# A change to a kernel

A Trainium2 kernel in raw Bass. Each change is traced through the code before it is run; then its result is given, and at the end why.

## The inputs

From the reference program:

~~~python
D_MODEL = 1024
BATCH = 1
SEQ = 256
DEPTH = 2
N_HEADS = 16
HEAD_DIM = D_MODEL // N_HEADS
ROPE_THETA = 10000.0
N_MIXERS = 2
DN_ALPHA = (2 * DEPTH) ** 0.25
DN_BETA = (8 * DEPTH) ** -0.25
LN_EPS = 1e-5
NEG = -1e30
FORCE = 1e9
NSA_KV_GROUPS = 4
NSA_HPG = N_HEADS // NSA_KV_GROUPS
NSA_KV_DIM = NSA_KV_GROUPS * HEAD_DIM
NSA_CMP_LEN = 32
NSA_CMP_STRIDE = 16
NSA_CMP_HIDDEN = 256
NSA_SEL_BLOCK = 64
NSA_SEL_TOPN = 16
NSA_WINDOW = 512
NSA_QB = 64
NSA_IN_DIM = D_MODEL + 6 * NSA_KV_DIM + 3 * N_HEADS
MOBA_BLOCK = 256
MOBA_TOPK = 3
MOBA_QB = 16
MOBA_IN_DIM = 3 * D_MODEL
N_EXPERTS = 16
N_GROUPS = 4
EXPERTS_PER_GROUP = N_EXPERTS // N_GROUPS
TOP_K = 2
D_EXPERT = 512
N_NSA_LAYERS = (DEPTH + 1) // 2
N_MOBA_LAYERS = DEPTH // 2
kernel_name = 'nsa_moba_interleaved_grouped_moe_deepnorm'
~~~

The reference program's inputs, by name, type and shape:

~~~text
x: float32 [1, 256, 1024]
nsa_w_in: float32 [1, 1024, 2608]
nsa_w_out: float32 [1, 1024, 1024]
nsa_cmp_k_w1: float32 [1, 2048, 256]
nsa_cmp_k_w2: float32 [1, 256, 64]
nsa_cmp_v_w1: float32 [1, 2048, 256]
nsa_cmp_v_w2: float32 [1, 256, 64]
nsa_cmp_k_pos: float32 [1, 32, 64]
nsa_cmp_v_pos: float32 [1, 32, 64]
moba_w_in: float32 [1, 1024, 3072]
moba_w_out: float32 [1, 1024, 1024]
router_w: float32 [1024, 16]
router_bias: float32 [16]
moe_w_gate: float32 [2, 16, 1024, 512]
moe_w_up: float32 [2, 16, 1024, 512]
moe_w_down: float32 [2, 16, 512, 1024]
ln_g: float32 [2, 2, 1024]
ln_b: float32 [2, 2, 1024]
~~~

## The kernel

This version passes the check below. Parts that the changes do not touch are left out, as marked.

~~~python
from collections import namedtuple
from contextlib import ExitStack
import numpy as np
import concourse.bass as bass
from concourse import mybir
F32 = mybir.dt.float32
F32R = mybir.dt.float32r
BF16 = mybir.dt.bfloat16
I32 = mybir.dt.int32
ALU = mybir.AluOpType
ACT = mybir.ActivationFunctionType
AX = mybir.AxisListType
P = 128
D, S = 1024, 256
T = S // P
KJ = D // P
H, DH = 16, 64
G, HPG = 4, 4
UNIT = 512
# ... lines 20 to 22 left out
CL, CS = 32, 16
NC = (S - CL) // CS + 1
CH = 256
E, EG = 16, 4
# ... lines 27 to 29 left out
SLOTS = 64
ROUNDS = S // SLOTS
WBUF = 3
SLOT = 8
DUOS = PAIRS // 2
CONST = {}
# ... lines 36 to 42 left out
def constants():
    c = np.zeros((P, NCONST), np.float32)
    def put(name, a):
        at, n = CONST[name]
# ... lines 47 to 77 left out
def build(nc, x, consts, w_in0, w_out0, cmp_kw1, cmp_kw2, cmp_vw1, cmp_vw2, cmp_kpos, cmp_vpos,
          w_in1, w_out1, router_w, router_b, w_gate, w_up, w_down, ln_g, ln_b, out):
    ctx = ExitStack()
    with ctx:
# ... lines 82 to 86 left out
        wh = sb("wh", [P, WBUF, UNIT], F32R)
        wl = sb("wl", [P, WBUF, UNIT], F32R)
        cst = sb("cst", [P, NCONST])
        X = sb("X", [P, T, D])
        xh = sb("xh", [P, KJ, S], F32R)
        xl = sb("xl", [P, KJ, S], F32R)
# ... lines 93 to 95 left out
        R5 = sb("R5", [P, 3 * D])
        R6 = sb("R6", [P, 3 * D])
        small = sb("small", [P, 832])
        rw = sb("rw", [P, KJ, E])
# ... lines 100 to 102 left out
        over = sb("over", [1, 2], I32)
        ps = ctx.enter_context(nc.psum_tensor("ps", [P, 8, 512], F32))
        def const(name):
            at, n = CONST[name]
            return cst[:, at:at + n]
        ident = const("ident")
        used = [0]
        def tiny(n):
            used[0] += n
# ... lines 112 to 118 stand in the diff
        stage = [R6[:, n * UNIT:(n + 1) * UNIT] for n in range(2)]
        rope_b = [R6[:, (2 + n) * UNIT:(3 + n) * UNIT] for n in range(2)]
        Pb = [R5[:, n * 768:(n + 1) * 768] for n in range(3)]
        PTb = [R6[:, n * 768:(n + 1) * 768].rearrange("p (a k) -> p a k", a=2) for n in range(2)]
        wgt = R5[:, 2048:2432].rearrange("p (j c) -> p j c", j=KJ)
        lnw = R5[:, 0:2 * D].rearrange("p (w c) -> p w c", w=2)
        stat_kv = [R5[:, n * 1024:(n + 1) * 1024].rearrange("p (m g n) -> p m g n", m=CL // 2, g=G) for n in range(2)]
# ... lines 126 to 140 left out
        Pm = wh[:, 0].rearrange("p (a e c) -> p a e c", a=T, e=4)
# ... lines 142 to 144 left out
        gates = tiny(T * 3 * H).rearrange("p (a h) -> p a h", a=T)
# ... lines 146 to 148 left out
        coef = tiny(12).rearrange("p (b t a) -> p b t a", b=3, t=T)
# ... lines 150 to 154 left out
        rb = tiny(E)
        sc = tiny(T * E).rearrange("p (a e) -> p a e", a=T)
        bs = tiny(T * E).rearrange("p (a e) -> p a e", a=T)
        cg = tiny(T * E * EG)
        ch = tiny(T * E * EG)
        rank = tiny(T * E)
        sel2 = tiny(T * E)
        gs = tiny(T * EG)
        gsel = tiny(T * EG)
        sel = tiny(T * E).rearrange("p (a e) -> p a e", a=T)
        wsum = tiny(T)
        pos = tiny(T * E).rearrange("p (a e) -> p a e", a=T)
        gate = tiny(T * E).rearrange("p (a e) -> p a e", a=T)
# ... lines 168 to 170 left out
        x_in, ident_in, c_in, s_in = sem("x_in"), sem("ident_in"), sem("c_in"), sem("s_in")
        landed = [[sem(f"landed{s}_{h}") for h in range(2)] for s in range(SLOT)]
        w_hi, w_lo, w_used = sem("w_hi"), sem("w_lo"), sem("w_used")
        cmpw_used = sem("cmpw_used")
        bconst = sem("bconst")
        out_done = sem("out_done")
# ... lines 177 to 187 stand in the diff
        LN = namedtuple("LN", "stats rstd x_ready")
# ... lines 189 to 197 stand in the diff
        XD = namedtuple("XD", "w " + " ".join(RD._fields) + " shift")
        spare = [XD(*(sem(f"{n}_more{l}") for n in XD._fields)) for l in range(2)]
        NSA_COLS = [1024, 1536, 2048, 0, 512]
        ROPE0 = [2, 0]
        ROPED = [8, 8]
        LAST = [11, 12]
        U0 = [0, 7]
        OUT = [5, 6, 13, 14]
        STREAM = ([("unit", 0), ("unit", 1), ("unit", 2), ("cmp", 0), ("cmp", 1), ("unit", 3), ("unit", 4), ("unit", 5),
                   ("unit", 6)] + [("moe", n) for n in range(6 * PAIRS)] + [("unit", u) for u in range(7, 15)]
                  + [("moe", 6 * PAIRS + n) for n in range(6 * PAIRS)])
        AT = {what: c for c, what in enumerate(STREAM)}
        def in_slot(what):
            return ring[:, AT[what] % SLOT]
        def landing(what, h):
            c = AT[what]
            n = sum(1 for b in range(c % SLOT, c + 1, SLOT) if h == 0 or STREAM[b][0] != "moe")
            return landed[c % SLOT][h], 16 * n
        def wait_consumed(eng, what):
            kind, n = what
            if kind == "cmp":
                eng.wait_ge(cmpw_used, 1)
# ... lines 220 to 244 stand in the diff
            return min(n + 1, 6) + (n >= 10) if l == 0 else max(0, n + 1 - 8)
        ITEMS = [[(jq, br, 2 * (br - 1) + jq // 4, [256 * (br - 1) + 64 * (2 * (jq // 4) + a) for a in range(2)])
                  for jq in range(H // 2) for br in (1, 2)],
                 [(j, 1, j, [128 * j + 64 * a for a in range(2)]) for j in range(H // 2)]]
        BRANCHES = [2, 1]
        block = ctx.enter_context(nc.Block())
        @block.sync
        def _(sp):
            def unit_src(u):
                if u < 5:
                    return w_in0[:, NSA_COLS[u]:NSA_COLS[u] + UNIT]
                if u < 7:
                    return w_out0[:, (u - 5) * UNIT:(u - 4) * UNIT]
                if u < 13:
                    return w_in1[:, (u - 7) * UNIT:(u - 6) * UNIT]
# ... lines 260 to 263 left out
            def load_unit(u):
                what = ("unit", u)
                slot_free(what)
                for h in range(2):
                    sp.dma_start(in_slot(what).rearrange("p (j n) -> p j n", j=KJ)[:, 4 * h:4 * h + 4],
                                 unit_src(u).rearrange("(j p) n -> p j n", p=P)[:, 4 * h:4 * h + 4]
                                 ).then_inc(landing(what, h)[0], 16)
            def load_cmp(s, w):
                what = ("cmp", s)
                slot_free(what)
                for h in range(2):
                    m = slice(8 * h, 8 * h + 8)
                    sp.dma_start(in_slot(what).rearrange("p (m n) -> p m n", m=CL // 2)[:, m],
                                 w.rearrange("(m p) n -> p m n", p=P)[:, m]).then_inc(landing(what, h)[0], 16)
# ... lines 278 to 282 left out
            def load_expert(n):
# ... lines 284 to 287 left out
                sp.dma_start(in_slot(what), expert_src(l, 2 * i + k % 2, k // 2)).then_inc(landing(what, 0)[0], 16)
# ... lines 289 to 292 left out
            def spare_rounds(rd, l):
                with sp.Fori(0, ROUNDS - 1) as rho:
                    with sp.Fori(0, PAIRS) as i:
                        experts = [sp.snap(2 * i), sp.snap(2 * i + 1)]
                        sp.wait_ge(rd.gathered, sp.snap(2 * i + 2 * PAIRS * rho + 1))
# ... lines 298 to 302 left out
            sp.dma_start(X[:, :, :], x.rearrange("(a p) c -> p a c", p=P)).then_inc(x_in, 16)
# ... lines 304 to 310 left out
            sp.dma_start(rw[:, :, :], router_w.rearrange("(j p) n -> p j n", p=P)).then_inc(s_in, 16)
            sp.dma_start(rb, router_b.to_broadcast([P, E])).then_inc(s_in, 16)
# ... lines 313 to 318 left out
            for l in range(2):
                B, C = base[l], rbase[l]
# ... lines 321 to 343 left out
        def bc(ap, axis, n):
            ap = ap.unsqueeze(axis)
            shape = list(ap.shape)
            shape[axis] = n
            return ap.to_broadcast(shape)
# ... lines 349 to 351 left out
        def _(pe):
            mm, tp = nc.tensor.matmul, nc.tensor.transpose
# ... lines 354 to 360 left out
            def project(l, i):
                B = base[l]
# ... lines 363 to 368 left out
                for j in range(KJ):
                    c = chunk(U0[l] + i, j)
                    pe.wait_ge(w_lo, c + 1)
                    for a in range(T):
                        to, tok = ps[:, (n + a) % 4, :], slice(a * P, (a + 1) * P)
# ... lines 374 to 380 left out
            def transpose_roped(l, r):
                B = base[l]
# ... lines 383 to 392 left out
            def scores(l, m):
                B = base[l]
                jq, br, jk, _ = ITEMS[l][m]
# ... lines 396 to 405 left out
                for t in range(T):
                    at, n = t * P, (t + 1) * P
# ... lines 408 to 411 left out
            def transpose_probs(l, m):
                B = base[l]
                pe.wait_ge(L.scaled, B.scaled + m + 1)
                if m >= 1:
                    pe.wait_ge(L.pt_sb, B.pt_sb + 2 * m)
                for a in range(2):
                    for b in range(3):
                        at = 384 * a + b * P
                        last = tp(ps[:, 4 + a, b * P:(b + 1) * P], Pb[m % 3][:, at:at + P], ident)
                last.then_inc(L.pt, 1)
            def times_v(l, m):
                B = base[l]
                jq, br, _, cols = ITEMS[l][m]
                nb = BRANCHES[l]
                pe.wait_ge(L.pt_sb, B.pt_sb + 2 * m + 2)
                if m % nb == 0 and jq >= 2:
                    pe.wait_ge(L.ot_sb, B.ot_sb + jq - 1)
# ... lines 429 to 432 left out
                pt = PTb[m % 2]
# ... lines 434 to 443 left out
                last.then_inc(L.pv, 1)
            def compressed_scores():
                pe.wait_ge(kct_sb, 1)
                pe.wait_ge(v_blocks, 1)
                for a in range(2):
                    mm(ps[:, 6 + a, 0:T * P], identb[:, :], bc(cmaskb[:, :, :], 2, H // 2), start=True, stop=False,
                       skip_group_check=True)
                for t in range(T):
                    for jq in range(H // 2):
                        for a in range(2):
                            h, g = slice(64 * a, 64 * a + 64), 2 * (jq // 4) + a
                            at = t * P + jq * CS
# ... lines 456 to 458 left out
            def compressed_probs_transposed():
                pe.wait_ge(c_scaled, 1)
                for u in range(2):
                    for t in range(T):
                        at = (t * 2 + u) * P
                        last = tp(ps[:, 7, u * S + t * P:u * S + (t + 1) * P], Pc[:, at:at + P], ident)
                last.then_inc(c_t, 1)
            def attention(l):
                n = len(ITEMS[l])
                for m in range(n + 3):
                    if m < n:
                        scores(l, m)
                    elif m < n + T:
                        pe.wait_ge(L.exp, base[l].exp + m - 1)
# ... lines 473 to 479 stand in the diff
                        transpose_probs(l, m - 2)
                    if l == 0 and m == 3:
# ... lines 482 to 525 stand in the diff
                        for k in range(2):
                            last = mm(ps[:, bank, at * n:(at + 1) * n], Xp[k][:, a, j, :],
                                      Pm[:, a].rearrange("p e c -> p (e c)")[:, 0:n],
                                      start=(a == 0 and k == 0), stop=(a == T - 1 and k == 1))
                last.then_inc(rd.gathered, 1)
            def to_hidden(to, xe, at, slots, done, parts=()):
                for j in range(KJ):
                    if j % 2 == 0 and parts:
                        pe.wait_ge(*parts[j // 2])
                    for e in range(2):
                        last = mm(ps[64 * e:64 * e + 64, to, :], xe[:, j, at + 64 * e:at + 64 * e + 64],
                                  slots[e][:, j * UNIT:(j + 1) * UNIT], start=(j == 0), stop=(j == KJ - 1))
# ... lines 538 to 546 left out
            def from_hidden(rd, slots, order):
                for k, w in order:
                    for e in range(2):
                        at = (2 * k + w) * UNIT
                        last = mm(ps[64 * e:64 * e + 64, 2 + w, :], hT[:, k, 64 * e:64 * e + 64], slots[e][:, at:at + UNIT],
# ... lines 552 to 554 left out
            def combine(rd, b, counts):
                for w in range(2):
                    pe.wait_ge(rd.y_lo, counts[w])
                    for a in range(T):
                        for k in range(2):
                            last = mm(ps[:, 4 + 2 * a + w, :], PmT[:, b, a, :], Yp[k][w],
                                      start=False, stop=(k == 1), skip_group_check=True)
                        last.then_inc(rd.comb, 1)
            def experts(l):
# ... lines 564 to 570 stand in the diff
                    slots = [in_slot(c) for c in chunks]
                    more = i // 2 + 1 < DUOS
                    part = 2 * (i % 2)
                    for w, done in ((0, rd.gate_done), (1, rd.up_done)):
                        for e in range(2):
                            pe.wait_ge(*landing(chunks[2 * w + e], 0))
# ... lines 577 to 586 left out
                    if i == 0:
                        pe.wait_ge(R.over, rbase[l].over + 1)
# ... lines 589 to 593 left out
                    if more:
                        pe.wait_ge(rd.onehot, g + 2)
# ... lines 596 to 598 left out
                    for e in range(2):
                        pe.wait_ge(*landing(chunks[4 + e], 0))
# ... lines 601 to 606 left out
            def spare_round(rd, rho):
                with pe.Fori(0, PAIRS) as i:
                    n1 = pe.snap(i + PAIRS * rho + 1)
                    pe.wait_ge(rd.onehot, n1)
# ... lines 611 to 626 left out
            for l in range(2):
                B, C = base[l], rbase[l]
                for a in range(T):
                    transpose_tile(a, L.xt, 2 * a, (lambda w: pe.wait_ge(x_in, 16)) if l == 0 else
                                   (lambda w: pe.wait_ge(N.x_ready, ready(1, a, w))))
                pe.wait_ge(L.xt_sb, B.xt_sb + 4)
                project(l, 0)
                project(l, 1)
                if l == 0:
# ... lines 636 to 647 left out
                    for w in range(2):
                        for h in range(2):
                            pe.wait_ge(*landing(("cmp", w), h))
# ... lines 651 to 666 left out
                    pe.wait_ge(w_lo, GATES + 1)
# ... lines 668 to 673 left out
                    last.then_inc(L.proj, 1)
                    pe.wait_ge(hgt_sb, 3)
                    pe.wait_ge(s_in, 112)
                    for k in range(2):
                        mm(ps[0:64, 6, 0:DH], hgT[:, k, 0:64], w2[:, 0, k, :], start=(k == 0), stop=(k == 1))
                    for u in range(2):
                        for k in range(2):
                            last = mm(ps[:, 6, (1 + u) * DH:(2 + u) * DH], vcols[:, k, u],
# ... lines 682 to 684 left out
                    transpose_roped(0, 7)
                    pe.wait_ge(kc_add, 1)
                    tp(ps[:, 7, 256:320], kcr[0:64, :], ident[0:64, 0:64]).then_inc(kct, 1)
                else:
                    for r in range(0, 8, 2):
                        transpose_roped(1, r)
# ... lines 691 to 716 stand in the diff
                most = pe.value_load(over[0:1, 0:1], min_val=0, max_val=S)
                with pe.If(most > SLOTS):
                    with pe.Fori(0, ROUNDS - 1) as rho:
                        spare_round(spare[l], rho)
        @block.scalar
        def _(act):
            copy = nc.scalar.copy
            def transposed(dst, a, signal, at, done):
                act.wait_ge(signal, at + 2 * a + 1)
                copy(dst[:, 0:4, a * P:(a + 1) * P], ps[:, 4 + 2 * a, :].rearrange("p (j t) -> p j t", j=4)).then_inc(done, 1)
            def split_hi(u, j):
                c = chunk(u, j)
                if j % 4 == 0:
# ... lines 730 to 735 stand in the diff
                a = r % 2
                if l == 0 and r < 4:
                    dst, n = kT[:, 2 * (r // 2):2 * (r // 2) + 2, a * P:(a + 1) * P], 2
                elif l == 0:
                    dst, n = qT[:, 4 * (r // 2 - 2):4 * (r // 2 - 1), a * P:(a + 1) * P], 4
                else:
                    d = qT if r < 4 else kT
                    dst, n = d[:, 4 * (r // 2 % 2):4 * (r // 2 % 2) + 4, a * P:(a + 1) * P], 4
                copy(dst, ps[:, 4 + r % 2, 0:n * P].rearrange("p (b t) -> p b t", b=n)).then_inc(L.tr_copied, 1)
            def copy_rows(rd, xe, bank, js, n):
                copy(xe[:, js.start:js.stop, 0:n], ps[:, bank, :].rearrange("p (j c) -> p j c", c=n)).then_inc(rd.xa, 1)
# ... lines 747 to 750 left out
            def experts(l):
                rd, g0 = main, DUOS * l
                for part in (1, 3):
                    act.wait_ge(rd.gathered, 4 * g0 + part + 1)
                    copy_rows(rd, XeT[0], part, range(2 * part, 2 * part + 2), 4 * SLOTS)
                for i in range(PAIRS):
# ... lines 757 to 764 left out
                    if i // 2 + 1 < DUOS:
                        part = 2 * (i % 2) + 1
                        act.wait_ge(rd.gathered, 4 * g + 4 + part + 1)
                        copy_rows(rd, XeT[(i // 2 + 1) % 2], 1, range(2 * part, 2 * part + 2), 4 * SLOTS)
            def spare_round(rd, rho):
                with act.Fori(0, PAIRS) as i:
                    n1 = act.snap(i + PAIRS * rho + 1)
                    act.wait_ge(rd.gathered, 2 * n1)
# ... lines 773 to 780 left out
            for l in range(2):
                B, C = base[l], rbase[l]
                for n in range(4):
                    act.wait_ge(L.xt, B.xt + n + 1)
                    a, w = divmod(n, 2)
                    copy(xh[:, 4 * w:4 * w + 4, a * P:(a + 1) * P], ps[:, n, :].rearrange("p (j t) -> p j t", j=4)
                         ).then_inc(L.xh, 1)
                if l == 0:
                    for i in range(5):
                        for j in range(KJ):
                            split_hi(i, j)
                            if i == 1 and j in (1, 3):
                                n = j // 2
                                act.wait_ge(L.proj, B.proj + n + 1)
                                copy(raw[:, n], bc(ps[:, n, :].rearrange("p (g c) -> p g c", g=2 * G), 2, 2)).then_inc(L.copied, 1)
# ... lines 796 to 798 left out
                            if i in (2, 3) and j in (4, 7):
                                n = 2 * (i - 1) + j // 7
                                act.wait_ge(L.proj, B.proj + n + 1)
                                act.wait_ge(L.rope_mul, n - 1)
                                c = 256 * (n // 2 - 1)
                                copy(V[0][:, n % 2, c:c + 256], ps[:, n % 4, 256:512]).then_inc(L.copied, 1)
                            if i in (3, 4) and j in (1, 2):
                                tr_copy(0, 2 * (i - 3) + j - 1)
                    wait_buffer(act, GATES)
                    act.wait_ge(s_in, 112)
                    copy(wh[:, GATES % WBUF, 0:KJ * 3 * H], wgt[:, :, :].rearrange("p j c -> p (j c)")).then_inc(w_hi, 1)
# ... lines 810 to 812 left out
                    copy(hgT, ps[:, 7, 0:2 * P].rearrange("p (k c) -> p k c", k=2)[:, :, 0:64]).then_inc(hgt_sb, 1)
                    for k in range(2):
                        copy(vcols[:, k].rearrange("p u (i c) -> p u i c", i=4),
                             bc(ps[:, 7, k * P + 64:(k + 1) * P].rearrange("p (u c) -> p u c", u=2), 2, 4)).then_inc(hgt_sb, 1)
                    act.wait_ge(L.proj, B.proj + 11)
                    nc.scalar.activation(gates, ps[:, 2, 0:128].rearrange("p (a h) -> p a h", a=T)[:, :, 0:3 * H],
                                         ACT.Sigmoid).then_inc(L.copied, 1)
# ... lines 820 to 822 left out
                    copy(kcT, ps[:, 7, 256:320]).then_inc(kct_sb, 1)
                else:
                    def values(c):
                        act.wait_ge(L.proj, B.proj + 9 + c)
                        copy(V[1][:, c % 2, (c // 2) * UNIT:(c // 2 + 1) * UNIT], ps[:, c % 4, :]).then_inc(L.copied, 1)
# ... lines 828 to 837 left out
                for m in range(n + 2):
                    if m < n:
                        act.wait_ge(L.mx, B.mx + m + 1)
                        if m >= 3:
                            act.wait_ge(L.pt, B.pt + m - 2)
                        for t in range(T):
                            for a in range(2):
                                c, w = t * P, (t + 1) * P
                                to = Pb[m % 3][:, 384 * a + c:384 * a + c + w]
                                last = nc.scalar.activation(to, ps[:, 2 * (m % 2) + a, c:c + w], ACT.Exp,
                                                            bias=nmax[:, m % 2, t, a:a + 1],
                                                            accum_out=sums[:, m % 3, t, a:a + 1])
                        last.then_inc(L.exp, 1)
                    if l == 0 and m == 1:
                        act.wait_ge(c_less, 1)
                        nc.scalar.activation(Pc, Pc, ACT.Exp).then_inc(c_exp, 1)
# ... lines 854 to 859 stand in the diff
                    copy(Xp[0][:, a, :, c], X[:, a].rearrange("p (c j) -> p j c", j=KJ)[:, :, c]).then_inc(R.xp, 1)
                for a in range(T):
# ... lines 862 to 869 stand in the diff
                with act.If(most > SLOTS):
                    act.wait_ge(main.comb, 2 * T * PAIRS * (l + 1))
                    with act.Fori(0, ROUNDS - 1) as rho:
                        spare_round(spare[l], rho)
                        act.wait_ge(spare[l].comb, 2 * T * PAIRS * (rho + 1))
                        act.sem_inc(round_over, 1)
        @block.gpsimd
        def _(pool):
            tt = nc.gpsimd.tensor_tensor
            steps = [0]
            def step(ins):
                steps[0] += 1
                ins.then_inc(pool_step, 1)
                pool.wait_ge(pool_step, steps[0])
            def weigh(rd, e0, n):
                return tt(GP[:, :, 0:n], Pm[:, :, 0:n], bc(gate[:, :, e0], 3, SLOTS), ALU.mult).then_inc(rd.gp, 1)
            def experts(l):
                rd = main
                for g in range(DUOS):
                    n = DUOS * l + g
                    pool.wait_ge(rd.onehot, n + 1)
# ... lines 891 to 893 left out
            def spare_round(rd, rho):
                with pool.Fori(0, PAIRS) as i:
                    pool.wait_ge(rd.onehot, pool.snap(i + PAIRS * rho + 1))
# ... lines 897 to 901 left out
            for l in range(2):
                B, C = base[l], rbase[l]
                for r in range(8):
                    pool.wait_ge(L.rope_mul, B.rope_mul + r + 1)
                    n = 256 if l == 0 and r < 4 else UNIT
                    tt(stage[r % 2][:, 0:n], stage[r % 2][:, 0:n], rope_b[r % 2][:, 0:n], ALU.add).then_inc(L.roped, 1)
                    if l == 0 and r == 7:
                        pool.wait_ge(kc_rope, 1)
                        n = 64
                        tt(kcr[0:n, :].rearrange("p (u c) -> p u c", u=2), bc(kca[0:n, :], 1, 2), bc(kcb[0:n, :], 1, 2),
                           ALU.add).then_inc(kc_add, 1)
                for m in range(len(ITEMS[l])):
                    pool.wait_ge(L.coef, B.coef + m + 1)
# ... lines 915 to 917 left out
                    tt(p3[:, :, P:3 * P], p3[:, :, P:3 * P], bc(c[:, 1], 2, 2 * P), ALU.mult).then_inc(L.scaled, 1)
                for k in (2 * l, 2 * l + 1):
                    for t in range(T):
                        pool.wait_ge(N.stats, k * T + t + 1)
                        tt(rstd[:, t:t + 1], ve[:, t:t + 1], half[:, t:t + 1], ALU.pow).then_inc(N.rstd, 1)
                        if k == 2 * l:
                            for w in range(2):
                                c = slice(64 * w, 64 * w + 64)
                                pool.wait_ge(R.xp, C.xp + 2 * t + w + 1)
                                tt(Xp[1][:, t, :, c], X[:, t].rearrange("p (c j) -> p j c", j=KJ)[:, :, c],
                                   Xp[0][:, t, :, c], ALU.subtract).then_inc(R.xl, 1)
                    if k == 2 * l:
                        pool.wait_ge(R.table, C.table + 1)
                        experts(l)
                        pool.wait_ge(R.over, C.over + 1)
                        most = pool.value_load(over[0:1, 0:1], min_val=0, max_val=S)
                        with pool.If(most > SLOTS):
                            pool.wait_ge(main.comb, 2 * T * PAIRS * (l + 1))
# ... lines 936 to 940 left out
        def _(dve):
            tt, ts, copy = nc.vector.tensor_tensor, nc.vector.tensor_scalar, nc.vector.tensor_copy
            stt = nc.vector.scalar_tensor_tensor
            steps = [0]
            def step(ins):
                steps[0] += 1
                ins.then_inc(dve_step, 1)
                dve.wait_ge(dve_step, steps[0])
# ... lines 949 to 963 left out
            def split_lo(u, j):
                c = chunk(u, j)
                dve.wait_ge(w_hi, c + 1)
                tt(wl[:, c % WBUF], in_slot(("unit", u))[:, j * UNIT:(j + 1) * UNIT], wh[:, c % WBUF], ALU.subtract).then_inc(w_lo, 1)
# ... lines 968 to 979 left out
            def rope(l, r):
                B = base[l]
# ... lines 982 to 990 left out
                src, to, to_b = ps[:, n % 4, 0:nh * DH], stage[r % 2][:, 0:nh * DH], rope_b[r % 2][:, 0:nh * DH]
                if l == 0 and nh == 8:
                    src = src.rearrange("p (a i c) -> p a i c", a=2, i=4)
                    to, to_b = (v.rearrange("p (i a c) -> p a i c", a=2, i=4) for v in (to, to_b))
                else:
                    src, to, to_b = (v.rearrange("p (h c) -> p h c", h=nh) for v in (src, to, to_b))
# ... lines 997 to 1005 left out
            def attention_max(l, m):
                B = base[l]
# ... lines 1008 to 1020 left out
            def compressed_scale():
# ... lines 1022 to 1029 left out
                tt(p3, p3, bc(csum, 2, CS), ALU.mult).then_inc(c_scaled, 1)
            def compressed_copy():
                dve.wait_ge(c_t, 1)
                copy(PTc, ps[:, 7, :].rearrange("p (u t) -> p u t", u=2)).then_inc(c_t_sb, 1)
            def coefficients(l, m):
                B = base[l]
                jq, br, _, _ = ITEMS[l][m]
                dve.wait_ge(L.exp, B.exp + m + 1)
                if m >= 3:
                    dve.wait_ge(L.scaled, B.scaled + m - 2)
# ... lines 1040 to 1046 left out
                last.then_inc(L.coef, 1)
            def half_stats(t, w, bank, signal, n):
                dve.wait_ge(signal, n)
                return nc.vector.bn_stats(bst[:, t, w, :], ps[:, bank + w, :])
            def layer_norm(k, t, bank, ln_in, ln_n):
                step(nc.vector.bn_aggr(mv[:, t], bst[:, t].rearrange("p w s -> p (w s)")))
                ts(ve[:, t:t + 1], mv[:, t, 1:2], EPS, None, ALU.add).then_inc(N.stats, 1)
                dve.wait_ge(ln_in, ln_n)
                for w in range(2):
                    c = slice(w * UNIT, (w + 1) * UNIT)
                    last = stt(X[:, t, c], ps[:, bank + w, :], mv[:, t, 0:1], lnw[:, 0, c], ALU.subtract, ALU.mult)
# ... lines 1058 to 1063 left out
                for w in range(2):
                    c = slice(w * UNIT, (w + 1) * UNIT)
                    dve.wait_ge(dve_step, first + w)
                    stt(X[:, t, c], X[:, t, c], rstd[:, t:t + 1], lnw[:, 1, c], ALU.mult, ALU.add).then_inc(N.x_ready, 1)
            def ranks(v, n, out_):
                c1 = cg[:, 0:n * EG * EG].rearrange("p (g i j) -> p g i j", i=EG, j=EG)
                low = bc(const("lower").rearrange("p (i j) -> p i j", i=EG), 1, n)
# ... lines 1071 to 1099 stand in the diff
            def copy_rows(rd, xe, bank, js, n):
                copy(xe[:, js.start:js.stop, 0:n], ps[:, bank, :].rearrange("p (j c) -> p j c", c=n)).then_inc(rd.xe, 1)
            def hidden(rd):
                by_row = lambda v: v.rearrange("p (c k) -> p k c", k=FJ)
                tt(hid.rearrange("p (k c) -> p k c", k=FJ), by_row(sg), by_row(ps[:, 1, :]), ALU.mult).then_inc(rd.h, 1)
            def copy_hidden(rd):
                copy(hT, ps[:, 0, :].rearrange("p (k c) -> p k c", k=FJ)).then_inc(rd.ht_sb, 1)
            def slot_tables(rd, b):
                gt = ps[:, 3, 0:T * P]
                ts(PmT[:, b], gt.rearrange("p (a c) -> p a c", a=T), 0.0, None, ALU.is_gt)
                nc.vector.tensor_reduce(slot_gate, gt, AX.X, ALU.add).then_inc(rd.gsum, 1)
            def rest_y(rd, w):
                stt(Yp[1][w], ps[:, 2 + w, :], slot_gate, Yp[0][w], ALU.mult, ALU.subtract).then_inc(rd.y_lo, 1)
            def experts(l):
                rd, g0 = main, DUOS * l
                for part in (0, 2):
                    dve.wait_ge(rd.gathered, 4 * g0 + part + 1)
                    copy_rows(rd, XeT[0], part, range(2 * part, 2 * part + 2), 4 * SLOTS)
                for i in range(PAIRS):
                    n, g = PAIRS * l + i, DUOS * l + i // 2
                    more = i // 2 + 1 < DUOS
                    if more and i % 2 == 0:
                        dve.wait_ge(rd.gathered, 4 * g + 4)
# ... lines 1123 to 1131 left out
                    if more:
                        part = 2 * (i % 2)
                        dve.wait_ge(rd.gathered, 4 * g + 4 + part + 1)
# ... lines 1135 to 1138 left out
            def spare_round(rd, rho):
                ts(pos, pos, float(-SLOTS), None, ALU.add).then_inc(rd.shift, 1)
                with dve.Fori(0, PAIRS) as i:
# ... lines 1142 to 1144 left out
                    dve.wait_ge(rd.gathered, 2 * n1)
# ... lines 1146 to 1156 left out
            for l in range(2):
                B, C = base[l], rbase[l]
                if l == 0:
# ... lines 1160 to 1170 left out
                    dve.wait_ge(w_hi, GATES + 1)
                    tt(wl[:, GATES % WBUF, 0:KJ * 3 * H], wgt[:, :, :].rearrange("p j c -> p (j c)"),
                       wh[:, GATES % WBUF, 0:KJ * 3 * H], ALU.subtract).then_inc(w_lo, 1)
# ... lines 1174 to 1193 left out
                n, nb = len(ITEMS[l]), BRANCHES[l]
                for m in range(n + 4):
# ... lines 1196 to 1201 left out
                    if 2 <= m < n + 2:
                        dve.wait_ge(L.pt, B.pt + m - 1)
                        copy(PTb[m % 2][:, 0, :], ps[:, 4, 0:3 * P]).then_inc(L.pt_sb, 1)
                    if l == 0 and m == 2:
                        compressed_scale()
# ... lines 1207 to 1231 stand in the diff
                with dve.If(most > SLOTS):
                    dve.wait_ge(main.comb, 2 * T * PAIRS * (l + 1))
                    with dve.Fori(0, ROUNDS - 1) as rho:
                        spare_round(spare[l], rho)
                        dve.wait_ge(spare[l].comb, 2 * T * PAIRS * (rho + 1))
                        dve.sem_inc(round_over, 1)
                n = 2 * T * (PAIRS * (l + 1) - 1)
                half_stats(0, 0, 4, main.comb, n + 1)
                half_stats(1, 0, 6, main.comb, n + 2)
                step(half_stats(0, 1, 4, main.comb, n + 3))
                layer_norm(2 * l + 1, 0, 4, R.ln_in, C.ln_in + 32)
                step(half_stats(1, 1, 6, main.comb, n + 4))
                layer_norm(2 * l + 1, 1, 6, R.ln_in, C.ln_in + 32)
# ... lines 1245 to 1247 left out
def kernel(**inputs):
# ... lines 1249 to 1251 left out
    places = lambda p: np.ascontiguousarray(p[0].reshape(CL // 2, 2 * DH).T)
# ... lines 1253 to 1273 left out
~~~

## The check

Each version is built for the chip and then run in the instruction-level simulator with its race detector on. The run must end, and the outputs must be finite and agree with the reference within bounds. A version can fail by a data race, a semaphore race, a deadlock, NaN or inf, wrong values, a read of memory that it has not written, or a refusal by the build. The simulator fills memory that was never written with NaN and refuses most reads of bytes that still belong to an earlier tile.

## Change 1, to the kernel above

~~~diff
--- before.py
+++ after.py
@@ -112,7 +112,7 @@
             assert used[0] <= 832
             return small[:, used[0] - n:used[0]]
         qT = R2[:, :].rearrange("p (j t) -> p j t", j=KJ)
-        OT = [R6[:, 1536 + j * S:1536 + (j + 1) * S] for j in range(6)] + [R5[:, 2304 + j * S:2304 + (j + 1) * S] for j in range(2)]
+        OT = [xh, xl]
         xTr = R3[:, :].rearrange("p (j t) -> p j t", j=KJ)
         Xp = [v[:, :, :].rearrange("p j t -> p (j t)").rearrange("p (a j c) -> p a j c", a=T, j=KJ) for v in (xh, xl)]
         XeT = [v[:, :].rearrange("p (j c) -> p j c", j=KJ) for v in (R2, R3)]
@@ -177,11 +177,11 @@
         padded, round_over = sem("padded"), sem("round_over")
         dve_step, pool_step = sem("dve_step"), sem("pool_step")
         LS = namedtuple("LS", "xt xh xt_sb proj rope_mul roped copied tr tr_copied s_done mx exp coef scaled "
-                              "pt pt_sb pv ot_sb mix ln_in")
+                              "pt pt_sb pv ot_hi ot_sb mix ln_in")
         L = LS(*(sem(n) for n in LS._fields))
         base = [LS(*[0] * len(LS._fields)),
                 LS(xt=4, xh=4, xt_sb=4, proj=11, rope_mul=8, roped=8, copied=7, tr=8, tr_copied=8, s_done=16, mx=16, exp=16,
-                   coef=16, scaled=16, pt=16, pt_sb=32, pv=16, ot_sb=8, mix=4, ln_in=32)]
+                   coef=16, scaled=16, pt=16, pt_sb=32, pv=16, ot_hi=8, ot_sb=8, mix=4, ln_in=32)]
         kcvc_t, stat_done, gelu, hg_t, hgt_sb, w2_done, kc_rope, kc_add, kct, kct_sb, v_blocks = (
             sem(n) for n in "kcvc_t stat_done gelu hg_t hgt_sb w2_done kc_rope kc_add kct kct_sb v_blocks".split())
         c_scored, c_less, c_exp, c_scaled, c_t, c_t_sb = (sem(f"cmp_{n}") for n in "scored less exp scaled t t_sb".split())
@@ -189,9 +189,9 @@
         N = LN(*(sem(f"ln_{n}") for n in LN._fields))
         def ready(k, t, w):
             return 2 * (k * T + t) + w + 1
-        RT = namedtuple("RT", "xt xt_sb logits score sel pos hot table over xp xl ln_in")
+        RT = namedtuple("RT", "xt xt_sb logits score sel pos table over xp xl ln_in")
         R = RT(*(sem(f"route_{n}") for n in RT._fields))
-        rbase = [RT(*[0] * len(RT._fields)), RT(xt=4, xt_sb=4, logits=T, score=T, sel=T, pos=T, hot=1, table=1, over=1,
+        rbase = [RT(*[0] * len(RT._fields)), RT(xt=4, xt_sb=4, logits=1, score=1, sel=1, pos=1, table=1, over=1,
                                                xp=2 * T, xl=2 * T, ln_in=32)]
         RD = namedtuple("RD", "gate_done up_done gathered onehot gp silu h xe xa gt gsum ht ht_sb y0 y y_hi y_lo comb")
         main = RD(*(sem(f"{n}_main") for n in RD._fields))
@@ -220,25 +220,28 @@
             elif kind == "moe":
                 i, k = divmod(n, 6)
                 eng.wait_ge((main.gate_done, main.up_done, main.y)[k // 2], i + 1)
-            elif n in OUT:
-                l, w = divmod(OUT.index(n), 2)
-                eng.wait_ge(L.mix, base[l].mix + T + w + 1)
             else:
                 eng.wait_ge(w_lo, chunk(n, KJ - 1) + 1)
-        GATES = 5 * KJ
-        chunk = lambda u, j: u * KJ + j if u < 5 else GATES + 1 + (u - 7) * KJ + j
+        CHUNKS = ([(u, j) for u in range(5) for j in range(KJ)] + [("gates", 0)]
+                  + [(u, j) for u in range(5, 15) for j in range(KJ)])
+        NUMBER = {uj: c for c, uj in enumerate(CHUNKS)}
+        GATES = NUMBER["gates", 0]
+        chunk = lambda u, j: NUMBER[u, j]
         def wait_buffer(eng, c):
             c -= WBUF
             if c < 0:
                 return
-            if c == GATES:
+            u, j = CHUNKS[c]
+            if u == "gates":
                 eng.wait_ge(L.proj, 11)
-                return
-            l, v, j = (0, c // KJ, c % KJ) if c < GATES else (1, (c - GATES - 1) // KJ, (c - GATES - 1) % KJ)
-            if j == KJ - 1:
-                eng.wait_ge(L.proj, base[l].proj + 2 * (v + 1))
+            elif j < KJ - 1:
+                eng.wait_ge(w_used, sum(1 for v, i in CHUNKS[:c + 1] if v != "gates" and i < KJ - 1))
+            elif u in OUT:
+                l, w = divmod(OUT.index(u), 2)
+                eng.wait_ge(L.mix, base[l].mix + 2 * w + 2)
             else:
-                eng.wait_ge(w_used, (5 * l + v) * (KJ - 1) + j + 1)
+                l = int(u > 6)
+                eng.wait_ge(L.proj, base[l].proj + 2 * (u - U0[l] + 1))
         def ropes(l, n):
             return max(0, min(n + 1 - ROPE0[l], ROPED[l]))
         def copies(l, n):
@@ -473,7 +476,7 @@
                         for w in range(2):
                             seed(2 * (m - n) + w, m - n, w, False)
                     else:
-                        mix_out(l, 0, 0, range(0, 6))
+                        mix_out(l, 0, range(0, 3))
                     if l == 0 and m == 1:
                         compressed_scores()
                     if 2 <= m < n + 2:
@@ -482,44 +485,39 @@
                         compressed_probs_transposed()
                     if m >= 3:
                         times_v(l, m - 3)
-            def mix_out(l, a, w, js):
+            def mix_out(l, w, js):
                 B, u = base[l], OUT[2 * l + w]
                 for j in js:
-                    if a == 0 and w == 0:
+                    c = chunk(u, j)
+                    if w == 0:
                         pe.wait_ge(L.ot_sb, B.ot_sb + j + 1)
-                    if a == 0 and j % 4 == 0:
-                        pe.wait_ge(*landing(("unit", u), j // 4))
-                    last = mm(ps[:, 2 * a + w, :], OT[j][:, a * P:(a + 1) * P],
-                              in_slot(("unit", u))[:, j * UNIT:(j + 1) * UNIT],
-                              start=False, stop=(j == KJ - 1), skip_group_check=True)
-                if j == KJ - 1:
-                    last.then_inc(L.mix, 1)
+                    pe.wait_ge(w_lo, c + 1)
+                    for a in range(T):
+                        to, tok = ps[:, 2 * a + w, :], slice(a * P, (a + 1) * P)
+                        mm(to, OT[0][:, j, tok], wh[:, c % WBUF], start=False, stop=False, skip_group_check=True)
+                        mm(to, OT[0][:, j, tok], wl[:, c % WBUF], start=False, stop=False, skip_group_check=True)
+                        last = mm(to, OT[1][:, j, tok], wh[:, c % WBUF], start=False, stop=(j == KJ - 1), skip_group_check=True)
+                        if j == KJ - 1:
+                            last.then_inc(L.mix, 1)
+                    if j < KJ - 1:
+                        last.then_inc(w_used, 1)
             def seed(bank, a, w, stop):
                 mm(ps[:, bank, :], const("alphai"), X[:, a, w * UNIT:(w + 1) * UNIT],
                    start=True, stop=stop, skip_group_check=True)
             def logits(l, a):
                 pe.wait_ge(R.xt_sb, rbase[l].xt_sb + 2 * a + 2)
                 for j in range(KJ):
-                    last = mm(ps[:, 7 * a, 0:E], xTr[:, j, a * P:(a + 1) * P], rw[:, j, :],
+                    last = mm(ps[:, 0, a * E:(a + 1) * E], xTr[:, j, a * P:(a + 1) * P], rw[:, j, :],
                               start=(j == 0), stop=(j == KJ - 1))
-                last.then_inc(R.logits, 1)
-            def count_before(a):
+                return last
+            def count_before():
                 before, ones = const("before"), const("ones")
-                if a == 0:
-                    mm(ps[:, 1, 0:E], before, sel[:, 0], start=True, stop=True).then_inc(R.pos, 1)
-                    return
+                mm(ps[:, 7, 0:E], before, sel[:, 0], start=True, stop=True)
                 mm(ps[:, 7, E:2 * E], before, sel[:, 1], start=True, stop=False)
                 mm(ps[:, 7, E:2 * E], ones, sel[:, 0], start=False, stop=True)
                 for b in range(T):
                     last = mm(ps[0:1, 7, 2 * E:3 * E], ones[:, 0:1], sel[:, b], start=(b == 0), stop=(b == T - 1))
                 last.then_inc(R.pos, 1)
-            def gather_tile(bank, js, n, a):
-                for at, j in enumerate(js):
-                    for k in range(2):
-                        last = mm(ps[:, bank, at * n:(at + 1) * n], Xp[k][:, a, j, :],
-                                  Pm[:, a].rearrange("p e c -> p (e c)")[:, 0:n],
-                                  start=(at == 0 and a == 0 and k == 0), stop=(a == T - 1 and k == 1), skip_group_check=True)
-                return last
             def gather(rd, bank, js, n):
                 for at, j in enumerate(js):
                     for a in range(T):
@@ -564,7 +562,7 @@
                 rd = main
                 pe.wait_ge(rd.onehot, DUOS * l + 1)
                 for bank in range(4):
-                    gather_tile(bank, (2 * bank, 2 * bank + 1), 4 * SLOTS, 1).then_inc(rd.gathered, 1)
+                    gather(rd, bank, (2 * bank, 2 * bank + 1), 4 * SLOTS)
                 for i in range(PAIRS):
                     n, g = PAIRS * l + i, DUOS * l + i // 2
                     chunks = [("moe", 6 * n + k) for k in range(6)]
@@ -691,26 +689,17 @@
                         transpose_roped(1, r + 1)
                         project(1, 2 + r // 2)
                 attention(l)
-                mix_out(l, 0, 0, range(6, KJ))
-                mix_out(l, 0, 1, range(KJ))
-                mix_out(l, 1, 0, range(KJ))
+                mix_out(l, 0, range(3, KJ))
+                mix_out(l, 1, range(KJ))
                 transpose_tile(0, R.xt, 4, lambda w: pe.wait_ge(N.x_ready, ready(2 * l, 0, w)))
-                mix_out(l, 1, 1, range(0, 4))
                 logits(l, 0)
-                mix_out(l, 1, 1, range(4, KJ))
-                pe.wait_ge(R.sel, C.sel + 1)
-                count_before(0)
                 for w in range(2):
                     seed(4 + w, 0, w, True)
                 transpose_tile(1, R.xt, 6, lambda w: pe.wait_ge(N.x_ready, ready(2 * l, 1, w)))
-                logits(l, 1)
-                pe.wait_ge(R.hot, C.hot + 1)
-                pe.wait_ge(R.xl, C.xl + 2)
-                for bank in range(4):
-                    gather_tile(bank, (2 * bank, 2 * bank + 1), 4 * SLOTS, 0)
+                logits(l, 1).then_inc(R.logits, 1)
                 seed(6, 1, 0, True)
-                pe.wait_ge(R.sel, C.sel + 2)
-                count_before(1)
+                pe.wait_ge(R.sel, C.sel + 1)
+                count_before()
                 pe.wait_ge(R.xl, C.xl + 2 * T)
                 experts(l)
                 pe.wait_ge(R.over, C.over + 1)
@@ -730,6 +719,12 @@
                     act.wait_ge(*landing(("unit", u), j // 4))
                 wait_buffer(act, c)
                 copy(wh[:, c % WBUF], in_slot(("unit", u))[:, j * UNIT:(j + 1) * UNIT]).then_inc(w_hi, 1)
+            def out_hi(l, m):
+                B, nb = base[l], BRANCHES[l]
+                if m >= 4 and (m - 4) % nb == nb - 1:
+                    act.wait_ge(L.pv, B.pv + m - 3)
+                    jq = (m - 4) // nb
+                    copy(OT[0][:, jq], ps[:, 6 + jq % 2, 0:S]).then_inc(L.ot_hi, 1)
             def tr_copy(l, r):
                 B = base[l]
                 act.wait_ge(L.tr, B.tr + r + 1)
@@ -854,6 +849,14 @@
                     if m >= 2:
                         act.wait_ge(L.pt, B.pt + m - 1)
                         copy(PTb[m % 2][:, 1, :], ps[:, 5, 0:3 * P]).then_inc(L.pt_sb, 1)
+                    out_hi(l, m)
+                    if n - 4 <= m < n - 1:
+                        split_hi(OUT[2 * l], m - n + 4)
+                for m in (n + 2, n + 3):
+                    out_hi(l, m)
+                for w in range(2):
+                    for j in range(3 - 3 * w, KJ):
+                        split_hi(OUT[2 * l + w], j)
                 def rows_hi(a, w):
                     c = slice(64 * w, 64 * w + 64)
                     act.wait_ge(N.x_ready, ready(2 * l, a, w))
@@ -862,8 +865,8 @@
                     rows_hi(a, 0)
                     transposed(xTr, a, R.xt, C.xt, R.xt_sb)
                     rows_hi(a, 1)
-                    act.wait_ge(R.logits, C.logits + a + 1)
-                    nc.scalar.activation(sc[:, a], ps[:, 7 * a, 0:E], ACT.Sigmoid).then_inc(R.score, 1)
+                act.wait_ge(R.logits, C.logits + 1)
+                nc.scalar.activation(sc, ps[:, 0, 0:T * E].rearrange("p (a e) -> p a e", a=T), ACT.Sigmoid).then_inc(R.score, 1)
                 experts(l)
                 act.wait_ge(R.over, C.over + 1)
                 most = act.value_load(over[0:1, 0:1], min_val=0, max_val=S)
@@ -1071,29 +1074,28 @@
                 step(tt(c1, bc(v, 2, EG), bc(v, 3, EG), ALU.subtract))
                 step(tt(c1, c1, low, ALU.is_gt))
                 step(nc.vector.tensor_reduce(out_, c1, AX.X, ALU.add))
-            def choose(C, a):
-                dve.wait_ge(R.score, C.score + a + 1)
-                step(tt(bs[:, a], sc[:, a], rb, ALU.add))
+            def choose(C):
+                dve.wait_ge(R.score, C.score + 1)
+                step(tt(bs, sc, bc(rb, 1, T), ALU.add))
                 groups = lambda v: v.rearrange("p (g e) -> p g e", e=EG)
-                b3, r3, s3, c3 = groups(bs[:, a]), groups(rank[:, 0:E]), groups(sel2[:, 0:E]), groups(ch[:, 0:E])
-                ranks(b3, EG, r3)
+                b3 = bs.rearrange("p a (g e) -> p (a g) e", e=EG)
+                r3, s3, c3 = groups(rank), groups(sel2), groups(ch[:, 0:T * E])
+                ranks(b3, T * EG, r3)
                 ts(s3, r3, 1.5, None, ALU.is_lt)
                 step(stt(c3, r3, 1.5, b3, ALU.is_lt, ALU.mult))
-                step(nc.vector.tensor_reduce(gs[:, 0:EG], c3, AX.X, ALU.add))
-                ranks(gs[:, 0:EG].unsqueeze(1), 1, gsel[:, 0:EG].unsqueeze(1))
-                stt(groups(sel[:, a]), bc(gsel[:, 0:EG], 2, EG), 0.5, s3, ALU.is_lt, ALU.mult).then_inc(R.sel, 1)
-            def gate_values(C, a):
-                dve.wait_ge(R.sel, C.sel + a + 1)
-                w = ch[:, 0:E]
-                step(tt(w, sc[:, a], sel[:, a], ALU.mult))
-                step(nc.vector.tensor_reduce(wsum[:, a:a + 1], w, AX.X, ALU.add))
-                step(nc.vector.reciprocal(wsum[:, a:a + 1], wsum[:, a:a + 1]))
-                return ts(gate[:, a], w, wsum[:, a:a + 1], None, ALU.mult)
-            def places(C, a):
-                dve.wait_ge(R.pos, C.pos + a + 1)
-                step(stt(pos[:, a], ps[:, 1, 0:E] if a == 0 else ps[:, 7, E:2 * E], 1.0, sel[:, a], ALU.add, ALU.mult))
-            def one_hot_tile(a):
-                return tt(Pm[:, a, 0:4], bc(const("slot"), 1, 4), bc(pos[:, a, 0:4], 2, SLOTS), ALU.is_equal)
+                step(nc.vector.tensor_reduce(gs, c3, AX.X, ALU.add))
+                ranks(groups(gs), T, groups(gsel))
+                stt(sel.rearrange("p a (g e) -> p (a g) e", e=EG), bc(gsel, 2, EG), 0.5, s3, ALU.is_lt, ALU.mult).then_inc(R.sel, 1)
+            def gate_values(C):
+                dve.wait_ge(R.sel, C.sel + 1)
+                w = ch[:, 0:T * E].rearrange("p (a e) -> p a e", a=T)
+                step(tt(w, sc, sel, ALU.mult))
+                step(nc.vector.tensor_reduce(wsum, w, AX.X, ALU.add))
+                step(nc.vector.reciprocal(wsum, wsum))
+                tt(gate, w, bc(wsum, 2, E), ALU.mult).then_inc(R.table, 1)
+            def places(C):
+                dve.wait_ge(R.pos, C.pos + 1)
+                step(stt(pos, ps[:, 7, 0:T * E].rearrange("p (a e) -> p a e", a=T), 1.0, sel, ALU.add, ALU.mult))
             def one_hot(rd, e0, n):
                 return tt(Pm[:, :, 0:n], bc(bc(const("slot"), 1, n), 1, T), bc(pos[:, :, e0], 3, SLOTS), ALU.is_equal
                           ).then_inc(rd.onehot, 1)
@@ -1207,25 +1209,28 @@
                     if l == 0 and m == 3:
                         compressed_copy()
                     if m >= 4 and (m - 4) % nb == nb - 1:
-                        dve.wait_ge(L.pv, B.pv + m - 3)
                         jq = (m - 4) // nb
-                        copy(OT[jq], ps[:, 6 + jq % 2, 0:S]).then_inc(L.ot_sb, 1)
-                half_stats(0, 0, 0, L.mix, B.mix + 1)
-                step(half_stats(0, 1, 0, L.mix, B.mix + 2))
+                        dve.wait_ge(L.ot_hi, B.ot_hi + jq + 1)
+                        tt(OT[1][:, jq], ps[:, 6 + jq % 2, 0:S], OT[0][:, jq], ALU.subtract).then_inc(L.ot_sb, 1)
+                    if n - 3 <= m < n:
+                        split_lo(OUT[2 * l], m - n + 3)
+                for w in range(2):
+                    for j in range(3 - 3 * w, KJ):
+                        split_lo(OUT[2 * l + w], j)
+                        if w and j == 3:
+                            half_stats(0, 0, 0, L.mix, B.mix + 1)
+                        if w and j == 5:
+                            half_stats(1, 0, 2, L.mix, B.mix + 2)
+                step(half_stats(0, 1, 0, L.mix, B.mix + 3))
                 layer_norm(2 * l, 0, 0, L.ln_in, B.ln_in + 32)
+                step(half_stats(1, 1, 2, L.mix, B.mix + 4))
                 transposed(xTr, 0, R.xt, C.xt, R.xt_sb)
-                half_stats(1, 0, 2, L.mix, B.mix + 3)
-                choose(C, 0)
-                step(half_stats(1, 1, 2, L.mix, B.mix + 4))
                 layer_norm(2 * l, 1, 2, L.ln_in, B.ln_in + 32)
-                places(C, 0)
-                one_hot_tile(0).then_inc(R.hot, 1)
                 transposed(xTr, 1, R.xt, C.xt, R.xt_sb)
-                step(gate_values(C, 0))
-                choose(C, 1)
-                gate_values(C, 1).then_inc(R.table, 1)
-                places(C, 1)
-                one_hot_tile(1).then_inc(main.onehot, 1)
+                choose(C)
+                gate_values(C)
+                places(C)
+                one_hot(main, slice(0, 4), 4)
                 nc.vector.tensor_reduce(over[0:1, 0:1], ps[0:1, 7, 2 * E:3 * E], AX.X, ALU.max).then_inc(R.over, 1)
                 experts(l)
                 most = dve.value_load(over[0:1, 0:1], min_val=0, max_val=S)
~~~

### Trace

1. The hunks, in order.
- `OT = [xh, xl]`: attention output moves from R6/R5 into the F32R tensors.
- `LS` gains `ot_hi` (base 8); `RT` loses `hot`, and four bases drop to 1.
- `wait_consumed`, `CHUNKS`, `wait_buffer`: output units 5, 6, 13, 14 become chunks of `wh`/`wl`.
- PE: `mix_out` runs three passes per chunk; `logits`, `count_before`, `gather` use banks 0, 7 and 0–3; `gather_tile` goes.
- ACT: `out_hi`, `split_hi` for output units, one sigmoid.
- DVE: subtract into `OT[1]`, `split_lo`, statistics inside the loop, routing over both tiles at once.

2. Chunk numbers. Units 0–4 are 0..39, gates 40, unit 5 is 41..48, unit 6 is 49..56, unit 7 starts at 57, unit 13 at 105, total 121. `w_hi` and `w_lo` count one per chunk, so `c + 1` holds if ACT and DVE split in this order. ACT does unit 5 j=0..2 at m=12..14 (l=0, n=16), then j=3..7, then unit 6; DVE does the same at m=13..15 and after. Order agrees.

3. `wait_buffer`. Chunk 41 looks at 38 (unit 4, j=6): `w_used` ≥ 35 = 5·7. Chunk 42 looks at 39: `proj` ≥ 10. Chunk 43 looks at gates: `proj` ≥ 11. Chunk 44 looks at 41: `w_used` ≥ 36, posted by `mix_out` w=0, j=0. Chunk 51 looks at 48: `mix` ≥ 2. Chunk 57 looks at 54 (unit 6, j=5): `w_used` ≥ 35+7+6 = 48. Chunk 107 looks at 104 (unit 12, j=7): `proj` ≥ 11+12 = 23. PE posts `w_used` only for j<7 and `mix` twice at j=7, so the totals meet.

4. Does the new ACT wait close a cycle in attention? `out_hi(l, m)` waits `pv` ≥ m−3, which is `times_v(m-4)`, issued in PE trip m−1. ACT trip m already waits `pt` ≥ m−1, posted by PE trip m, after that `times_v`. So the wait adds no new dependency there. DVE trip m waits for `ot_hi`, hence for ACT trip m; that needs `mx` ≥ m+1 while m<n. The place of `attention_max` lies in left-out lines; the printed DVE wait `pt` ≥ m−1 already precedes the output step. `times_v` at m'=2·jq needs `ot_sb` ≥ jq−1, made in ACT/DVE trip m'+1 for nb=2 or m'+2 for nb=1, while PE issues it in trip m'+3. Closed.

5. The tail. At m=n+2 PE runs `mix_out(l, 0, range(0, 3))` before `times_v(n-1)`. It needs `ot_sb` ≥ 3 and `w_lo` through chunk 43. For l=1, n=8, jq=2 is written in trip 6, and chunks 105..107 are split by DVE trips 5..7. All precede anything that waits for `times_v(n-1)`. ACT's extra `out_hi` at n+2 and n+3 then supplies jq up to 7; ACT's j=3 split waits for w=0, j=0, already issued. No deadlock.

6. Is the store into `xh` safe against projection? ACT copies after `pv`; PE's projection matmuls come earlier in its stream, and the Trainium skill states that matmuls complete in program order. DVE writes `xl` after `ot_hi`. Both tensors are F32R, filled by a copy and by a subtraction with one PSUM input, so the split is rounded at its producer.

7. The sharper question: `Xp` views the same `xh`/`xl`. `rows_hi(0, 0)` runs once `x_ready` for tile 0 exists, which needs only `mix` ≥ 3, while PE may still run the a=1, j=7 matmuls. `Xp[0][:, 0]` covers flat elements 0..1023, i.e. `OT` j=0..3. The outstanding reads are j=7, token tile 1: 1920..2047. Reads of j=0..3 precede the third `mix` increment in PE order. `Xp[0][:, 1]` waits for tile 1's `x_ready`, behind `mix` ≥ 4. Pool's `Xp[1]` waits `R.xp`. Closed by the address split.

8. `Pm` is `wh[:, 0]`, and layer 0's output chunks 42, 45, 48, 51, 54 use that buffer. DVE writes `Pm` after `half_stats(1, 1, 2, L.mix, B.mix + 4)`, after the last output matmul. In layer 1 chunk 57 also lands in buffer 0; ACT first waits `L.xt`, which PE posts after the previous experts' gathers. Closed. Views of `wh`/`wl` in lines 126–144 that are not printed cannot be tested.

9. Ring slots. Units 5 and 6 are read by ACT and by DVE's subtraction, no longer by PE. `w_lo` ≥ last chunk + 1 follows both, so `wait_consumed` covers the new readers.

10. PSUM banks. Seeds fill 0,1 at m=n and 2,3 at m=n+1 with start. `mix_out` accumulates with start=False: w=0 in banks 0 and 2, w=1 in 1 and 3. `half_stats(0, 0)` reads bank 0 after `mix`+1, `half_stats(1, 0)` bank 2 after `mix`+2, while PE is on 1 and 3. In DVE's loop the second half's j=3 and j=5 chunks need only earlier PE work, so these waits are met. ACT and DVE read one output bank in turn through `ot_hi`.

11. `logits(l, 0)` writes bank 0. It follows `transpose_tile(0)`, which waits for tile 0's `x_ready`, after LN read banks 0 and 1. Tile 1's start clears bits but not tile 0's columns 0..15, a finished group. The sigmoid waits for the single `R.logits` increment. `count_before` uses bank 7 columns 0..47 after `logits(1)` has waited for the xTr copies. The middle group (`before`, then `ones`) is not interrupted. Later seeding of bank 7 is preceded by the `R.over` wait, posted after `places`.

12. Routing shapes. `ranks(b3, 8, r3)` uses cg[0:128], exactly the size T·E·EG = 128; `ranks(groups(gs), 2, ...)` uses 32. `rank`, `sel2` hold 32. `wsum` [P,2] is broadcast over 16. `ts(s3, ...)` is unstepped but followed by stepped DVE work before `sel` reads it. `R.table` follows the whole `gate`. Single increments match bases of 1.

13. `one_hot(main, ...)` posts `onehot` once; PE then gathers banks 0–3, posting `gathered` four times. Bank 0's sigmoid read precedes `choose`, banks 1–3 were released by LN in the same DVE stream. `R.xl` ≥ C.xl+4 is awaited first. No waiter on the removed `R.hot` remains in the printed lines.

14. No fault follows from the printed lines. The riskiest access is `rows_hi(0, ...)` over `xh` while output matmuls still run; it closes because `Xp[0][:, 0]` lies in j=0..3, already consumed at `mix`+3. What remains is hidden aliasing of `wh`, `wl`, `xh` or `xl` during attention. The forecast is that the version passes.

Verdict before the run: it passes the check (chance of passing: 81 in 100).

### Result

The version passed the check. It also gave the right result on a Trainium2 chip.

## Why change 1 passed

A near version failed with a data race:

~~~text
PsumBankConflict: PSUM bank conflict (core 0): PE WRITE(ps) and the earlier DVE READ(ps) both use PSUM bank 1, partitions 0-31, and nothing orders them: the earlier instruction is DVE instruction #244 and engine PE is only synchronized with DVE instructions through #243.
Prior Instruction I-5610 : DVE TensorReduce out=[dt.int32@over_set:[[2, 1], [1, 1]]] in=[dt.float32@ps_set+544:[[4096, 1], [1, 16]]] op=AluOpType.max axis=AxisListType.X  update:S[route_over]++1
[cut]
~~~

From that version to this one:

~~~diff
--- before.py
+++ after.py
@@ -513,9 +513,9 @@
             def count_before():
                 before, ones = const("before"), const("ones")
-                mm(ps[:, 1, 0:E], before, sel[:, 0], start=True, stop=True)
-                mm(ps[:, 1, E:2 * E], before, sel[:, 1], start=True, stop=False)
-                mm(ps[:, 1, E:2 * E], ones, sel[:, 0], start=False, stop=True)
+                mm(ps[:, 7, 0:E], before, sel[:, 0], start=True, stop=True)
+                mm(ps[:, 7, E:2 * E], before, sel[:, 1], start=True, stop=False)
+                mm(ps[:, 7, E:2 * E], ones, sel[:, 0], start=False, stop=True)
                 for b in range(T):
-                    last = mm(ps[0:1, 1, 2 * E:3 * E], ones[:, 0:1], sel[:, b], start=(b == 0), stop=(b == T - 1))
+                    last = mm(ps[0:1, 7, 2 * E:3 * E], ones[:, 0:1], sel[:, b], start=(b == 0), stop=(b == T - 1))
                 last.then_inc(R.pos, 1)
             def gather(rd, bank, js, n):
@@ -1096,5 +1096,5 @@
             def places(C):
                 dve.wait_ge(R.pos, C.pos + 1)
-                step(stt(pos, ps[:, 1, 0:T * E].rearrange("p (a e) -> p a e", a=T), 1.0, sel, ALU.add, ALU.mult))
+                step(stt(pos, ps[:, 7, 0:T * E].rearrange("p (a e) -> p a e", a=T), 1.0, sel, ALU.add, ALU.mult))
             def one_hot(rd, e0, n):
                 return tt(Pm[:, :, 0:n], bc(bc(const("slot"), 1, n), 1, T), bc(pos[:, :, e0], 3, SLOTS), ALU.is_equal
@@ -1232,5 +1232,5 @@
                 places(C)
                 one_hot(main, slice(0, 4), 4)
-                nc.vector.tensor_reduce(over[0:1, 0:1], ps[0:1, 1, 2 * E:3 * E], AX.X, ALU.max).then_inc(R.over, 1)
+                nc.vector.tensor_reduce(over[0:1, 0:1], ps[0:1, 7, 2 * E:3 * E], AX.X, ALU.max).then_inc(R.over, 1)
                 experts(l)
                 most = dve.value_load(over[0:1, 0:1], min_val=0, max_val=S)
~~~

The tight place is the last read of the routing counts. DVE runs `one_hot(main, slice(0, 4), 4)`, which posts `onehot`, and only then the `tensor_reduce` into `over`, which posts `R.over`. PE starts `experts` on `pe.wait_ge(rd.onehot, DUOS * l + 1)` and gathers into banks 0 to 3 at once. Its `R.over` wait stands under `if i == 0`, after those gathers. So the reduce may still be reading when the first gathers write.

This version puts the totals at `ps[0:1, 7, 2 * E:3 * E]`, outside banks 0 to 3. The near version had them in bank 1. The message's `ps_set+544` is 512 + 32, bank 1 column 2·E, and its `update:S[route_over]++1` names that reduce, DVE #244. PE was synchronized only through #243, likely the one-hot; the PE write is likely the bank 1 gather.

The rule is in the message, and the Trainium skill's PSUM page agrees: two engines may not use one bank and quadrant unordered, even at different addresses. The page adds that the chip raises `PSUM_COLLISION`; the near version on a chip is not run. The `xh` reuse also holds: `Xp[0][:, 0]` covers `OT` j=0 to 3, while the matmuls left after `mix` + 3 read j=7.

The trace in hindsight. The forecast was right. Step 11 came nearest: it put the counts in bank 7, columns 0 to 47, and the later seeding of bank 7 behind the `R.over` wait. That the bank 7 seed follows this wait rests on left-out lines. Step 13 cleared gather banks 0 to 3 correctly, but neither step said that the totals are read after `onehot` is posted, so that bank 1 would have raced. Step 14 ranked the `xh` overlap as riskiest instead.

One false detail. Step 4, "`times_v` at m'=2·jq", holds for nb=2 only; for nb=1 m' equals jq. Its m'+1, m'+2 and m'+3 stand.

The chunk, wait and address numbers in steps 2, 3, 5 and 7 recount correctly. The run found no fault from the hidden aliases that steps 8 and 14 left open.

To carry over. When scratch results move between PSUM banks, list every read of them that DVE issues after the increment releasing PE, and check that the banks PE writes before its next wait that covers those reads exclude theirs.
